# A change to a kernel

A Trainium2 kernel in Tile for eight cores. Each change is traced through the code before it is run; then its result is given, and at the end why.

## The inputs

From the reference program:

~~~python
D_MODEL = 2048
BATCH = 1
SEQ = 256
DEPTH = 2
N_META = 16
GRID_W = 64
GLA_HEADS = 4
GLA_DK = 128
GLA_DV = 256
GLA_RANK = 16
GLA_TAU = 16.0
GLA_CHUNK = 64
NA_HEADS = 16
NA_DH = 64
NA_WIN_H = 8
NA_WIN_W = 16
NA_QB = 16
NA_KB = 32
D_FF = 4 * D_MODEL
DEEPNORM_ALPHA = (2 * DEPTH) ** 0.25
DEEPNORM_BETA = (8 * DEPTH) ** -0.25
LN_EPS = 1e-5
MIX_WIDTH = GLA_HEADS * GLA_DV + NA_HEADS * NA_DH
PROJ_SIZES = (GLA_HEADS * GLA_DK, GLA_HEADS * GLA_DK, GLA_HEADS * GLA_DV, GLA_HEADS * GLA_DV,
              2 * GLA_RANK, NA_HEADS * NA_DH, NA_HEADS * NA_DH, NA_HEADS * NA_DH)
kernel_name = "hybrid_gla_natten_deepnorm_encoder"
_drawn_inputs = setup_float32
def setup_float32(seed: int = 0) -> dict:
    key = jax.random.key(0)
    ks = jax.random.split(key, 14)
    nrm = jax.random.normal
    f32 = jnp.float32
    p_total = sum(PROJ_SIZES)
    return {
        "x": nrm(ks[0], (BATCH, SEQ, D_MODEL), f32),
        "meta": nrm(ks[1], (N_META, D_MODEL), f32),
        "w_in": nrm(ks[2], (DEPTH, D_MODEL, p_total), f32) * D_MODEL ** -0.5,
        "gla_w_up": nrm(ks[3], (DEPTH, 2, GLA_RANK, GLA_HEADS * GLA_DK), f32) * GLA_RANK ** -0.5,
        "gla_b_up": 0.1 * nrm(ks[4], (DEPTH, 2, GLA_HEADS * GLA_DK), f32),
        "gla_norm_w": 1.0 + 0.02 * nrm(ks[5], (DEPTH, GLA_DV), f32),
        "na_rel_bias": 0.1 * nrm(ks[6], (DEPTH, NA_HEADS, 2 * NA_WIN_H - 1, 2 * NA_WIN_W - 1), f32),
        "w_out": nrm(ks[7], (DEPTH, MIX_WIDTH, D_MODEL), f32) * (MIX_WIDTH ** -0.5 * DEEPNORM_BETA),
        "ln1_w": 1.0 + 0.02 * nrm(ks[8], (DEPTH, D_MODEL), f32),
        "ln1_b": 0.02 * nrm(ks[9], (DEPTH, D_MODEL), f32),
        "w_ff1": nrm(ks[10], (DEPTH, D_MODEL, D_FF), f32) * D_MODEL ** -0.5,
        "w_ff2": nrm(ks[11], (DEPTH, D_FF, D_MODEL), f32) * (D_FF ** -0.5 * DEEPNORM_BETA),
        "ln2_w": 1.0 + 0.02 * nrm(ks[12], (DEPTH, D_MODEL), f32),
        "ln2_b": 0.02 * nrm(ks[13], (DEPTH, D_MODEL), f32),
    }
def setup_float32(seed=0):
    import zlib
    import numpy as np
    out = dict(_drawn_inputs(seed))
    spreads = {}
    factors = {'gla_b_up': 6.293, 'gla_norm_w': 8.0, 'na_rel_bias': 8.0}
    for name, (base, spread) in spreads.items():
        noise = np.random.default_rng([zlib.crc32(name.encode()), seed]).standard_normal(out[name].shape)
        drawn = base * np.exp(spread * noise) if base else spread * noise
        out[name] = __import__('jax').numpy.asarray(drawn.astype(out[name].dtype))
    for name, factor in factors.items():
        out[name] = (out[name] * factor).astype(out[name].dtype)
    return out
def setup_inputs():
    return {k: jnp.asarray(v).astype(jnp.bfloat16) for k, v in setup_float32(0).items()}
~~~

## The kernel

This version passes the check below. Parts that the changes do not touch are left out, as marked.

~~~python
from concourse import mybir, bass
AX = ("core_a", "core_b", "hbm")
NC8 = 8
T = 272
TP = 274
NM = 16
D = 2048
KT = 16
DEPTH = 2
ALPHA = (2 * DEPTH) ** 0.25
EPS = 1e-5
NEG = -30000.0
LEVELS = [32, 64, 128, 256]
def input_shard_spec():
    return {
        "x": (None, None, AX),
        "meta": (None, AX),
        "gla_w_up": (None, None, None, ("core_b", "hbm")),
        "gla_b_up": (None, None, ("core_b", "hbm")),
        "na_rel_bias": (None, ("core_b", "hbm"), None, None),
        "w_out": (None, None, AX),
        "w_ff1": (None, None, AX),
        "w_ff2": (None, AX, None),
    }
def mk(ap, off, dims):
    return bass.AP(ap.tensor, ap.offset + off, [list(ap.ap[0])] + [list(d) for d in dims])
def kernel(tc, ins, outs):
    nc = tc.nc
    bf = mybir.dt.bfloat16
    f32 = mybir.dt.float32
    u16 = mybir.dt.uint16
    ACT = mybir.ActivationFunctionType
    OP = mybir.AluOpType
    AXX = mybir.AxisListType.X
    G = [list(range(NC8))]
    V, S, P, PE, SY = nc.vector, nc.scalar, nc.gpsimd, nc.tensor, nc.sync
    out = outs[0]
    with (
# ... lines 39 to 46 left out
        tc.tile_pool(name="dr", bufs=1, space=bass.MemoryType.DRAM) as drp,
    ):
        S.preload_act_table_set("natural_log_exp_and_others")
        gpid = nc.partition_id()
# ... lines 51 to 60 left out
        xtok = cp.tile([128, 2, 256], bf, name="xtok")
        mtok = cp.tile([16, 256], bf, name="mtok")
        SY.dma_start(out=xtok[:], in_=ins["x"][0].rearrange("(a p) d -> p a d", p=128))
        SY.dma_start(out=mtok[:], in_=ins["meta"][:, :])
        ident = cp.tile([128, 128], bf, name="ident")
        P.memset(ident[:], 1.0)
        P.affine_select(out=ident[:], in_=ident[:], pattern=[[1, 128]], compare_op=OP.is_equal, fill=0.0, base=0, channel_multiplier=-1)
        prow = cp.tile([32, 128], bf, name="prow")
        lrow = cp.tile([128, 128], bf, name="lrow")
        wup = cp.tile([32, DEPTH, 2, 128], bf, name="wup")
# ... lines 71 to 74 left out
        S.dma_start(out=prow[16:20, :], in_=ins["gla_norm_w"][:, :].rearrange("l (j p) -> (l j) p", p=128))
        S.dma_start(out=prow[20:24, :], in_=ins["gla_b_up"][:, :, :].rearrange("l z p -> (l z) p"))
        def coll(outs_, n):
            return tc.collective(replica_groups=G, shared_outs=outs_, sems=n)
        def after(inst, prev):
            tc.add_manual_dep(inst.ins, prev.ins.name, mybir.DependencyInfo(mybir.DependencyClass.NoSync, mybir.DependencyReason.DATA), reason="order")
        def warm(n, rhs, prev=None):
            for _ in range(n):
                wps = pn.tile([128, 512], f32, name="wps", tag="pn")
                w = PE.matmul(wps[:], lhsT=ident[:], rhs=rhs, start=True, stop=True)
                if prev is not None:
                    after(w, prev)
                prev = w
        def send(cc, i, dst, src, pattern="R p f -> S p R f", kind="repeat"):
            inc = cc.remote_dma_broadcast_einops(dst, src, remote_sem=cc.sems[i], **{kind: pattern})
            cc.wait_inc(cc.sems[i], inc, acquire=[dst])
        hT = ap.tile([128, KT, TP], bf, name="hT")
        ex = ap.tile([128, 16, T], bf, name="ex", tag="ex")
        hown = ap.tile([128, 2, T], f32, name="hown")
        h0 = t1.tile([128, 2, T], bf, name="h0", tag="zb")
        with coll([hT[:]], 1) as cc:
            for j in range(2):
                pt = pa.tile([128, T], bf, name="pt", tag="pa")
                f = slice(128 * j, 128 * j + 128)
                PE.transpose(pt[:, 16:144], xtok[:, 0, f], ident[:])
                PE.transpose(pt[:, 144:272], xtok[:, 1, f], ident[:])
                mpt = PE.transpose(pt[:, 0:16], mtok[:, f], ident[0:16, 0:16])
                hcp = (V.tensor_copy if j else S.copy)(h0[:, j, :], pt[:])
                (S.copy if j else V.tensor_copy)(hown[:, j, :], pt[:])
            send(cc, 0, mk(hT[:], 0, [[2 * TP, 8], [TP, 2], [1, T]]), h0[:], "R p j f -> S p R j f")
            trig0 = cc.triggers[-1]
            warm(9, xtok[:].rearrange("p a d -> p (a d)"), mpt)
        NCOL = 800
        SEG = {"lr": (0, 32), "C": (32, 128), "D": (160, 128), "A": (288, 256), "B": (544, 256)}
        UNITS = {"lr": (0, 32), "C": (32, 128), "D": (160, 128), "A0": (288, 128), "A1": (416, 128), "B0": (544, 128), "B1": (672, 128)}
        UN = list(UNITS)
        def gate(dma, inst):
            if inst is not None:
                tc.add_manual_dep(dma.ins, inst.ins.name, mybir.DependencyInfo(mybir.DependencyClass.Sync, mybir.DependencyReason.DATA), reason="pace")
        def chunks_win(l, slot_tag, halves):
            wt = wp.tile([128, KT, NCOL], bf, name=f"win{l}", tag=slot_tag)
# ... lines 116 to 119 left out
            for n, (o, w) in SEG.items():
                c = col[n]
                nh = 1 if n == "lr" else halves
                st = KT // nh
                for h in range(nh):
                    ks = slice(h * st, h * st + st)
                    src = wsrc[:, ks, c:c + w] if isinstance(c, int) else wsrc[:, ks, bass.ds(c, w)]
                    todo.append((wt[:, ks, o:o + w], src))
            return todo
        def chunks_wout(l):
            wt = wp.tile([128, KT, 256], bf, name=f"wout{l}", tag=f"wout{l}")
            wout[l] = wt
            src = ins["w_out"][l].rearrange("(kt p) c -> p kt c", p=128)
            return [(wt[:, k:k + 8, :], src[:, k:k + 8, :]) for k in range(0, KT, 8)]
        def chunks_ff1(l, tag):
            wt = wp.tile([128, KT, 1024], bf, name=f"ff1{l}", tag=tag)
            wff1[l] = wt
            src = ins["w_ff1"][l].rearrange("(kt p) c -> p kt c", p=128)
            return [(wt[:, k:k + 8, c:c + 256], src[:, k:k + 8, c:c + 256]) for c in range(0, 1024, 256) for k in (0, 8)]
        def chunks_ff2(l, tag):
            wt = wp.tile([128, 8, 2048], bf, name=f"ff2{l}", tag=tag)
            wff2[l] = wt
            src = ins["w_ff2"][l].rearrange("(kt p) c -> p kt c", p=128)
            return [(wt[:, k:k + 1, :], src[:, k:k + 1, :]) for k in range(8)]
        def pump(todo, n, inst=None):
            for _ in range(min(n, len(todo))):
                o, i = todo.pop(0)
                d = SY.dma_start(out=o, in_=i)
                gate(d, inst)
# ... lines 149 to 154 left out
        def bias_load(l):
            bt = cp.tile([128, 4, 6, 64], bf, name=f"bt{l}", tag="bt")
            bts[l] = bt
            base = ins["na_rel_bias"][:, :, :, :]
            todo = []
            for half in range(2):
                src = bass.AP(base.tensor, base.offset + l * 1860 + (5 - half) * 31 - 48, [[1, 64], [465, 4], [31, 6], [1, 64]])
                for h in range(4):
                    sh = bass.AP(src.tensor, src.offset + 465 * h, [[1, 64], [31, 6], [1, 64]])
                    todo.append((bt[64 * half:64 * half + 64, h], sh))
            return todo
# ... lines 166 to 171 left out
        LN = ("ln1_w", "ln1_b", "ln2_w", "ln2_b")
# ... lines 173 to 175 left out
        ones_b = cp.tile([128, 1], bf, name="ones_b")
        V.memset(ones_b[:], 1.0)
        lnc = cp.tile([8, 128], bf, name="lnc")
        V.memset(lnc[:], 1.0 / D)
        lnm = cp.tile([8, 128], bf, name="lnm")
        V.memset(lnm[:], -1.0 / D)
        epsc = cp.tile([128, 1], f32, name="epsc")
        V.memset(epsc[:], EPS)
        msm = cp.tile([128, 128], bf, name="msm")
        V.memset(msm[:], 1.0 / 256)
        flip = cp.tile([128, 128], bf, name="flip")
# ... lines 187 to 189 left out
        mdiag = cp.tile([128, 4, 128], bf, name="mdiag")
# ... lines 191 to 197 left out
        wmask = cp.tile([128, 64], bf, name="wmask")
        P.memset(wmask[:], 3.0e38)
        for half in range(2):
            pr = slice(64 * half, 64 * half + 64)
            P.affine_select(out=wmask[pr, 0:48], in_=wmask[pr, 0:48], pattern=[[1, 48]], compare_op=OP.is_ge, fill=NEG, base=-55, channel_multiplier=1)
            P.affine_select(out=wmask[pr, 16:64], in_=wmask[pr, 16:64], pattern=[[-1, 48]], compare_op=OP.is_ge, fill=NEG, base=70 - 16, channel_multiplier=-1)
        def bias_mask(l):
            btv = bts[l][:].rearrange("p a b c -> p (a b) c")
            V.tensor_tensor(out=btv, in0=btv, in1=mk(wmask[:], 0, [[0, 24], [1, 64]]), op=OP.min)
        k0 = cp.tile([128, 2, T], bf, name="k0")
        q0 = cp.tile([128, 2, T], bf, name="q0")
        P.memset(k0[:], 0.0)
        P.memset(q0[:], 0.0)
        td = cp.tile([128, 4, 128], bf, name="td")
        tt = cp.tile([16, 2, 16], bf, name="tt")
        P.memset(td[:], 0.0)
        P.memset(tt[:], 0.0)
        C = cp.tile([128, 2 * (T + 1)], f32, name="C")
        V.memset(C[:], 0.0)
        ga = cp.tile([128, 5, 2, 17], f32, name="ga")
        V.memset(ga[:], 0.0)
        onesT = cp.tile([128, 1], f32, name="onesT")
        V.memset(onesT[:], 1.0)
        def lncol(which, l, j):
            return pown[:, 2 * which + l, j:j + 1]
        pp = pa.tile([128, 32], bf, name="pp", tag="pa")
        PE.transpose(pp[:], prow[:], ident[0:32, 0:32])
        pcol = cp.tile([128, 32], f32, name="pcol")
        V.tensor_copy(pcol[:], pp[:])
        id2 = cp.tile([2, 2], f32, name="id2")
# ... lines 228 to 230 left out
        q_ff10 = chunks_ff1(0, "s2")
        pump(q_ff10, 4, hcp)
        st_rx = ap.tile([8, 2, 2, T], bf, name="st_rx")
        def layernorm(cc, z, which, l, lo):
            n = T - lo
            zb = t1.tile([128, 2, T], bf, name="zb", tag="zb")
            sq = t1.tile([128, 2, T], bf, name="sq", tag="sq")
            V.tensor_copy(zb[:, :, lo:], z[:, :, lo:])
            S.activation(out=sq[:, :, lo:], in_=z[:, :, lo:], func=ACT.Square)
            st = ap.tile([1, 2, 2, T], bf, name="st", tag="lg")
            for i, src in enumerate((zb, sq)):
                ps = pa.tile([128, 512], f32, name="ps_st", tag="pa")
                for j in range(2):
                    PE.matmul(ps[0:1, 0:n], lhsT=ones_b[:], rhs=src[:, j, lo:], start=(j == 0), stop=(j == 1))
                S.copy(st[:, 0, i, lo:], ps[0:1, 0:n])
                V.tensor_tensor(out=st[:, 1, i, lo:], in0=ps[0:1, 0:n], in1=st[:, 0, i, lo:], op=OP.subtract)
            send(cc, 1, st_rx[:, :, :, lo:].rearrange("p h a f -> p (h a) f"), st[:, :, :, lo:].rearrange("p h a f -> p (h a) f"), "R p a f -> S (R p) a f")
            mu = pa.tile([128, 512], f32, name="mu", tag="pa")
            e2 = pa.tile([128, 512], f32, name="e2", tag="pa")
            for h in range(2):
                PE.matmul(mu[:, 0:n], lhsT=lnc[:], rhs=st_rx[:, h, 0, lo:], start=(h == 0), stop=(h == 1))
            for h in range(2):
                PE.matmul(e2[:, 0:n], lhsT=lnc[:], rhs=st_rx[:, h, 1, lo:], start=(h == 0), stop=(h == 1))
            msq = t1.tile([128, T], f32, name="msq", tag="rm")
            rstd = t1.tile([128, T], f32, name="rstd", tag="rstd")
            S.activation(out=msq[:, 0:n], in_=mu[:, 0:n], func=ACT.Square)
            V.scalar_tensor_tensor(out=rstd[:, 0:n], in0=e2[:, 0:n], scalar=EPS, in1=msq[:, 0:n], op0=OP.add, op1=OP.subtract)
            V.tensor_scalar(out=rstd[:, 0:n], in0=rstd[:, 0:n], scalar1=EPS, scalar2=None, op0=OP.max)
            S.activation(out=rstd[:, 0:n], in_=rstd[:, 0:n], func=ACT.Ln)
            S.activation(out=rstd[:, 0:n], in_=rstd[:, 0:n], func=ACT.Exp, scale=-0.5)
            zc = ap.tile([128, 2, T], f32, name="zc", tag="xg")
            for j in range(2):
                V.tensor_tensor(out=zc[:, j, 0:n], in0=z[:, j, lo:], in1=mu[:, 0:n], op=OP.subtract)
                V.tensor_tensor(out=zc[:, j, 0:n], in0=zc[:, j, 0:n], in1=rstd[:, 0:n], op=OP.mult)
                V.tensor_scalar(out=hown[:, j, lo:], in0=zc[:, j, 0:n], scalar1=lncol(2 * which, l, j), scalar2=lncol(2 * which + 1, l, j), op0=OP.mult, op1=OP.add)
            hb = t1.tile([128, 2, T], bf, name="hb", tag="zb")
            S.copy(hb[:, :, lo:], hown[:, :, lo:])
            dst8 = mk(hT[:], lo, [[2 * TP, 8], [TP, 2], [1, n]])
            send(cc, 3, dst8, hb[:, :, lo:], "R p j f -> S p R j f")
        negmu = ap.tile([128, T], f32, name="negmu")
        rstd_ = ap.tile([128, T], f32, name="rstd_")
        lnv = ap.tile([128, T], f32, name="lnv")
        def ln_send(cc, i, z, j, which, l, lo):
            n = T - lo
            zw = tp.tile([128, T], bf, name="zw")
            S.activation(out=zw[:, 0:n], in_=z[:, j, lo:], func=ACT.Copy, scale=lncol(2 * which, l, j))
            send(cc, i, mk(hT[:], j * TP + lo, [[2 * TP, 8], [1, n]]), zw[:, 0:n])
            if j == 0:
                stt["zb"] = t1.tile([128, 2, T], bf, name="zb", tag="zb")
                stt["sq"] = t1.tile([128, 2, T], bf, name="sq", tag="sq")
            V.tensor_copy(stt["zb"][:, j, lo:], z[:, j, lo:])
            S.activation(out=stt["sq"][:, j, lo:], in_=z[:, j, lo:], func=ACT.Square)
        stt = {}
        def ln_stats(cc, i, z, which, l, lo):
            n = T - lo
            st = ap.tile([1, 2, 2, T], bf, name="st", tag="lg")
            for si, src in enumerate((stt["zb"], stt["sq"])):
                ps = pa.tile([128, 512], f32, name="ps_st", tag="pa")
                for j in range(2):
                    mst = PE.matmul(ps[0:1, 0:n], lhsT=ones_b[:], rhs=src[:, j, lo:], start=(j == 0), stop=(j == 1))
                S.copy(st[:, 0, si, lo:], ps[0:1, 0:n])
                V.tensor_tensor(out=st[:, 1, si, lo:], in0=ps[0:1, 0:n], in1=st[:, 0, si, lo:], op=OP.subtract)
            send(cc, i, st_rx[:, :, :, lo:].rearrange("p h a f -> p (h a) f"), st[:, :, :, lo:].rearrange("p h a f -> p (h a) f"), "R p a f -> S (R p) a f")
            return mst
        def ln_fin(z, which, l, lo, rows):
            n = T - lo
            mu = pa.tile([128, 512], f32, name="mu", tag="pa")
            e2 = pa.tile([128, 512], f32, name="e2", tag="pa")
            for h in range(2):
                PE.matmul(mu[:, 0:n], lhsT=lnm[:], rhs=st_rx[:, h, 0, lo:], start=(h == 0), stop=(h == 1))
            for h in range(2):
                PE.matmul(e2[:, 0:n], lhsT=lnc[:], rhs=st_rx[:, h, 1, lo:], start=(h == 0), stop=(h == 1))
            S.copy(negmu[:, lo:], mu[:, 0:n])
            msq = t1.tile([128, T], f32, name="msq", tag="rm")
            S.activation(out=msq[:, lo:], in_=mu[:, 0:n], func=ACT.Square)
            V.scalar_tensor_tensor(out=lnv[:, lo:], in0=e2[:, 0:n], scalar=EPS, in1=msq[:, lo:], op0=OP.add, op1=OP.subtract)
            V.tensor_scalar(out=lnv[:, lo:], in0=lnv[:, lo:], scalar1=EPS, scalar2=None, op0=OP.max)
            S.activation(out=lnv[:, lo:], in_=lnv[:, lo:], func=ACT.Ln)
            S.activation(out=rstd_[:, lo:], in_=lnv[:, lo:], func=ACT.Exp, scale=-0.5)
            if rows:
                sd = t1.tile([2, T], f32, name="sd", tag="rm")
                S.activation(out=sd[:], in_=lnv[0:2, :], func=ACT.Exp, scale=0.5)
                V.tensor_scalar(out=sd[:], in0=sd[:], scalar1=id2[:, 1:2], scalar2=None, op0=OP.mult)
                V.scalar_tensor_tensor(out=mr[:], in0=negmu[0:2, :], scalar=id2[:, 0:1], in1=sd[:], op0=OP.mult, op1=OP.add)
            for j in range(2):
                P.tensor_tensor(out=hown[:, j, lo:], in0=z[:, j, lo:], in1=negmu[:, lo:], op=OP.add)
                P.tensor_tensor(out=hown[:, j, lo:], in0=hown[:, j, lo:], in1=rstd_[:, lo:], op=OP.mult)
                P.tensor_scalar(out=hown[:, j, lo:], in0=hown[:, j, lo:], scalar1=lncol(2 * which, l, j), scalar2=lncol(2 * which + 1, l, j), op0=OP.mult, op1=OP.add)
        mr = cp.tile([2, T], bf, name="mr")
        def set_wb(which, l):
            for i in range(2):
                c = (2 * which + i) * 32 + 16 * l
                V.tensor_copy(hT[:, :, T + i], wcol[:, c:c + 16])
        for l in range(DEPTH):
            last = l == DEPTH - 1
            lo = NM if last else 0
            nt = T - lo
            W = win[l]
            yo = ap.tile([128, 2, T], bf, name="yo")
            zin = None if l == 0 else z2
            def proj(name):
                o, w = UNITS[name]
                ps = pm.tile([128, 512], f32, name="ps_proj", tag="pm")
                for k in range(KT):
                    PE.matmul(ps[0:w, 0:T], lhsT=W[:, k, o:o + w], rhs=hT[:, k, 0:T], start=(k == 0), stop=(l == 0 and k == KT - 1))
                if l == 1 and name != "lr":
                    rank2(name, ps)
                return ps
            def rank2(name, ps):
                w = UNITS[name][1]
                PE.matmul(ps[0:w, 0:T], lhsT=cdr[:, UN.index(name), 0:w], rhs=mr[:], start=False, stop=True)
            def evac(dst, ps, scale=1.0, w=128):
                if l == 0:
                    S.activation(out=dst, in_=ps[0:w, 0:T], func=ACT.Copy, scale=scale)
                elif scale == 1.0:
                    V.tensor_tensor(out=dst, in0=ps[0:w, 0:T], in1=rstd_[0:w, :], op=OP.mult)
                else:
                    V.scalar_tensor_tensor(out=dst, in0=ps[0:w, 0:T], scalar=scale, in1=rstd_[0:w, :], op0=OP.mult, op1=OP.mult)
            with tc.If(gpid < 4, preferred_fallthrough_block=True) as cmp:
                if l:
                    ln_fin(zin, 1, 0, 0, True)
                ps_lr = proj("lr")
                ps_q = proj("C")
                if l == 1:
                    rank2("lr", ps_lr)
                lr = tp.tile([32, T], bf, name="lr")
                evac(lr[:], ps_lr, w=32)
                xg = ap.tile([128, 2, T], f32, name="xg", tag="xg")
                lg = ap.tile([128, 2, T], f32, name="lg", tag="lg")
                for z in range(2):
                    psg = pa.tile([128, 512], f32, name="psg", tag="pa")
                    PE.matmul(psg[:, 0:T], lhsT=wup[:, l, z, :], rhs=lr[:], start=True, stop=True)
                    i = 20 + 2 * l + z
                    V.tensor_scalar(out=lg[:, z, :], in0=psg[:, 0:T], scalar1=pcol[:, i:i + 1], scalar2=-80.0, op0=OP.add, op1=OP.max)
                    S.activation(out=lg[:, z, :], in_=lg[:, z, :], func=ACT.Exp, scale=-1.0)
                    S.activation(out=lg[:, z, :], in_=lg[:, z, :], func=ACT.Ln, bias=1.0)
                    V.tensor_scalar(out=xg[:, z, :], in0=psg[:, 0:T], scalar1=pcol[:, i:i + 1], scalar2=-159.0, op0=OP.add, op1=OP.max)
                for z in range(2):
                    V.scalar_tensor_tensor(out=lg[:, z, :], in0=lg[:, z, :], scalar=-1.0, in1=xg[:, z, :], op0=OP.mult, op1=OP.min)
                    V.tensor_tensor_scan(out=C[:, 273 * z + 1:273 * z + 273], data0=mk(onesT[:], 0, [[0, T]]), data1=lg[:, z, :], initial=0.0, op0=OP.mult, op1=OP.add)
                qq = ap.tile([128, T], bf, name="qq")
                evac(qq[:], ps_q, 128.0 ** -0.5)
                ps_k = proj("D")
                kk = ap.tile([128, T], bf, name="kk")
                evac(kk[:], ps_k)
                Ca = C[:]
                dg = tp.tile([128, 2, T], f32, name="arg", tag="arg")
                E = ap.tile([128, 4, T], bf, name="E")
# ... lines 379 to 386 left out
                gx = tp.tile([128, 5, 2, 17], f32, name="gx")
                S.activation(out=gx[:], in_=ga[:], func=ACT.Abs)
                gb = tp.tile([128, 5, 2, 17], bf, name="gb")
                S.activation(out=gb[:], in_=gx[:], func=ACT.Exp, scale=-1.0 / 16)
                qd = ap.tile([128, 2, T], bf, name="qd")
                kd = ap.tile([128, 2, T], bf, name="kd")
                V.tensor_tensor(out=qd[:], in0=E[:, 0:2, :], in1=mk(qq[:], 0, [[0, 2], [1, T]]), op=OP.mult)
                V.tensor_tensor(out=kd[:], in0=E[:, 2:4, :], in1=mk(kk[:], 0, [[0, 2], [1, T]]), op=OP.mult)
                kt_ = ap.tile([128, 4, 2, T], bf, name="kt_", tag="u")
                qt_ = ap.tile([128, 4, 2, T], bf, name="qt_", tag="stage")
# ... lines 397 to 409 left out
                FB = pn.tile([128, 4, 128], f32, name="FB", tag="pn")
# ... lines 411 to 414 left out
                A = [pa.tile([128, 512], f32, name=f"A{i}", tag="pa") for i in range(3)]
                for s in range(2):
                    o = 128 * s
                    for z in range(2):
                        K_, Q_ = kt_[:, 1, z], qt_[:, 1, z]
                        ko, qo = (0, 64) if z == 0 else (64, 0)
                        PE.matmul(A[s][ko:ko + 64, o + qo:o + qo + 64], lhsT=K_[:, o + ko:o + ko + 64], rhs=Q_[:, o + qo:o + qo + 64], start=True, stop=True)
                        K_, Q_ = kt_[:, 0, z], qt_[:, 0, z]
# ... lines 423 to 425 left out
                    for i in range(4):
                        for z in range(2):
                            K_, Q_ = k0[:, z], q0[:, z]
# ... lines 429 to 437 left out
                asb = ap.tile([128, 3, T], bf, name="asb", tag="asb")
# ... lines 439 to 442 left out
                vT = ap.tile([128, 2, T], bf, name="vT")
                for j in range(2):
                    evac(vT[:, j], proj(f"A{j}"))
                pv = pn.tile([128, 3, 256], bf, name="pv", tag="pn")
# ... lines 447 to 449 left out
                gvt = ap.tile([128, 3, 256], bf, name="gvt")
                V.tensor_copy(gvt[:, 0:2, :], pv[:, 0:2, :])
                S.copy(gvt[0:16, 2, :], pv[0:16, 2, :])
                ms = pn.tile([128, 512], f32, name="ms", tag="pn")
                pso = []
                for j in range(2):
                    jc = slice(128 * j, 128 * j + 128)
                    ps_o = pa.tile([128, 512], f32, name="ps_o", tag="pa")
# ... lines 458 to 466 left out
                    osq = tp.tile([128, T], bf, name="osq")
                    S.activation(out=osq[:], in_=ps_o[:, 0:T], func=ACT.Square)
                    PE.matmul(ms[:, 0:T], lhsT=msm[:], rhs=osq[:], start=(j == 0), stop=(j == 1))
                lr1 = ap.tile([128, 2, T], f32, name="lr1", tag="rmx")
                sr = ap.tile([128, 2, T], f32, name="sr")
                rr = ap.tile([128, 2, T], f32, name="rr")
                for j in range(2):
                    evac(rr[:, j], proj(f"B{j}"))
                    c = 16 + 2 * l + j
                    V.tensor_scalar(out=lr1[:, j], in0=rr[:, j], scalar1=-80.0, scalar2=None, op0=OP.max)
                    S.activation(out=lr1[:, j], in_=lr1[:, j], func=ACT.Exp, scale=-1.0)
                    S.activation(out=lr1[:, j], in_=lr1[:, j], func=ACT.Ln, bias=1.0)
                    P.tensor_scalar(out=rr[:, j], in0=rr[:, j], scalar1=pcol[:, c:c + 1], scalar2=None, op0=OP.mult)
                lms = t1.tile([128, T], f32, name="lms", tag="rstd")
                S.activation(out=lms[:], in_=ms[:, 0:T], func=ACT.Ln, bias=epsc[:])
                for j in range(2):
                    V.tensor_tensor(out=sr[:, j], in0=pso[j][:, 0:T], in1=rr[:, j], op=OP.mult)
                    V.scalar_tensor_tensor(out=lr1[:, j], in0=lms[:], scalar=0.5, in1=lr1[:, j], op0=OP.mult, op1=OP.add)
                    S.activation(out=lr1[:, j], in_=lr1[:, j], func=ACT.Exp, scale=-1.0)
                    V.tensor_tensor(out=yo[:, j], in0=sr[:, j], in1=lr1[:, j], op=OP.mult)
                warm(7, td[:].rearrange("p a b -> p (a b)"))
            with cmp.Else():
                if l:
                    ln_fin(zin, 1, 0, 0, True)
                bias_mask(l)
                bt = bts[l]
                nk = ap.tile([128, 2, T], bf, name="nk", tag="kd")
                nq = ap.tile([128, 2, T], bf, name="nq", tag="qd")
                nvt = ap.tile([128, 3, 256], bf, name="nvt", tag="gvt")
                pem = ap.tile([16, 4, 16], bf, name="pem")
                pes = []
                def softmax(sp, dst, np_, n):
                    nmx = tp.tile([128, 1], f32, name="nmx")
                    V.tensor_reduce(out=nmx[0:np_], in_=sp[0:np_, 0:n], axis=AXX, op=OP.max, negate=True)
                    sm = tp.tile([128, 1], f32, name="sm")
                    S.activation(out=dst, in_=sp[0:np_, 0:n], func=ACT.Exp, bias=nmx[0:np_], accum_out=sm[0:np_])
                    V.reciprocal(sm[0:np_], sm[0:np_])
                    V.tensor_scalar(out=dst, in0=dst, scalar1=sm[0:np_], scalar2=None, op0=OP.mult)
                for j in range(2):
                    evac(nk[:, j], proj("CD"[j]))
                if l == 0:
                    for j in range(2):
                        evac(nq[:, j], proj(f"A{j}"), 0.125)
                for j in range(2):
                    if l:
                        evac(nq[:, j], proj(f"A{j}"), 0.125)
                    pe4 = ap.tile([128, 2, 2, T], bf, name=f"pe{j}", tag=("rr", "rmx")[j])
                    pes.append(pe4)
                    for hh in range(2):
                        pr = slice(64 * hh, 64 * hh + 64)
                        for qt in range(2):
                            sp = pa.tile([128, 512], f32, name="sp", tag="pa")
                            PE.matmul(sp[:, 0:T], lhsT=nq[pr, j, 16 + 128 * qt:144 + 128 * qt], rhs=nk[pr, j, :], start=True, stop=False)
                            bsl = bt[:, 2 * j + hh, 2 - 2 * qt:6 - 2 * qt, :].rearrange("p a b -> p (a b)")
                            PE.matmul(sp[:, 16:T], lhsT=flip[:], rhs=bsl, start=False, stop=True)
                            softmax(sp, pe4[:, hh, qt], 128, T)
                        if not last:
                            sp = pa.tile([128, 512], f32, name="spm", tag="pa")
                            PE.matmul(sp[0:16, 0:16], lhsT=nq[pr, j, 0:16], rhs=nk[pr, j, 0:16], start=True, stop=True)
                            softmax(sp, pem[:, 2 * j + hh], 16, 16)
                pts = [ap.tile([128, 2, 3, T], bf, name=f"pts{j}", tag=("stage", "pts1")[j]) for j in range(2)]
                def ptrans(j, hh):
                    pT = pn.tile([128, 3, T], bf, name="pT", tag="pn")
                    for qt in range(2):
                        for i, (c0, cn) in enumerate(((16, 128), (144, 128), (0, 16))):
                            PE.transpose(pT[0:cn, i, 16 + 128 * qt:144 + 128 * qt], pes[j][:, hh, qt, c0:c0 + cn], ident[:])
                    if not last:
                        PE.transpose(pT[0:16, 2, 0:16], pem[:, 2 * j + hh], ident[0:16, 0:16])
                    V.tensor_copy(pts[j][:, hh, 0, 16:], pT[:, 0, 16:])
                    S.copy(pts[j][:, hh, 1, 16:], pT[:, 1, 16:])
                    V.tensor_copy(pts[j][0:16, hh, 2, lo:], pT[0:16, 2, lo:])
                for j in range(2):
                    nvT = tp.tile([128, T], bf, name="nvT")
                    evac(nvT[:], proj(f"B{j}"))
                    pv = pm.tile([128, 3, 128], bf, name="pvn", tag="pm")
                    PE.transpose(pv[:, 0, :], nvT[:, 16:144], ident[:])
                    PE.transpose(pv[:, 1, :], nvT[:, 144:272], ident[:])
                    PE.transpose(pv[0:16, 2, :], nvT[:, 0:16], ident[:])
                    vc = slice(128 * j, 128 * j + 128)
                    S.copy(nvt[:, 0:2, vc], pv[:, 0:2, :])
                    S.copy(nvt[0:16, 2, vc], pv[0:16, 2, :])
                yn = []
                def yhead(j, hh):
                    if hh == 0:
                        yn.append(pa.tile([128, 512], f32, name="ynps", tag="pa"))
                    pr = slice(64 * hh, 64 * hh + 64)
                    vr = slice(128 * j + 64 * hh, 128 * j + 64 * hh + 64)
                    PE.matmul(yn[j][pr, lo:T], lhsT=nvt[0:16, 2, vr], rhs=pts[j][0:16, hh, 2, lo:], start=True, stop=False)
                    for i in range(2):
                        PE.matmul(yn[j][pr, 16:T], lhsT=nvt[:, i, vr], rhs=pts[j][:, hh, i, 16:], start=False, stop=(i == 1))
                    if hh == 1:
                        S.copy(yo[:, j, lo:], yn[j][:, lo:T])
                ptrans(0, 0)
                ptrans(0, 1)
                yhead(0, 0)
                ptrans(1, 0)
                yhead(0, 1)
                ptrans(1, 1)
                yhead(1, 0)
                yhead(1, 1)
            if l == 0:
                pl = pa.tile([128, 128], bf, name="pl", tag="pa")
                PE.transpose(pl[:], lrow[:], ident[:])
                wcol = cp.tile([128, 128], bf, name="wcol")
                V.tensor_copy(wcol[:], pl[:])
                pown = cp.tile([128, 8, 2], f32, name="pown")
                V.tensor_copy(pown[:], wcol[:].rearrange("p (a f) -> p a f", f=16)[:, :, bass.ds(pid2, 2)])
            with coll([ex[:], hT[:], st_rx[:]], 5) as cc:
                for j in range(2):
                    send(cc, j, mk(ex[:], j * T + lo, [[2 * T, 8], [1, nt]]), yo[:, j, lo:])
                if l == 0:
                    pump(q_ff10, 99, cc.triggers[-1])
                set_wb(0, l)
                z1 = ap.tile([128, 2, T], f32, name="z1", tag="z")
                pmix = [pm.tile([128, 512], f32, name="ps_mix", tag="pm") for _ in range(2)]
                for par in range(2):
                    for j in range(2):
                        for k in range(par, 16, 2):
                            mm = PE.matmul(pmix[j][:, 0:nt], lhsT=wout[l][:, k, 128 * j:128 * j + 128], rhs=ex[:, k, lo:], start=(k == 0), stop=(k == 15))
                            if l == 0 and j == 0 and k == 0:
                                q_pre = chunks_ff2(0, "s3")
                                pump(q_pre, 2, mm)
                        if par:
                            V.scalar_tensor_tensor(out=z1[:, j, lo:], in0=hown[:, j, lo:], scalar=ALPHA, in1=pmix[j][:, 0:nt], op0=OP.mult, op1=OP.add)
                            ln_send(cc, 2 + j, z1, j, 0, l, lo)
                mst = ln_stats(cc, 4, z1, 0, l, lo)
                warm(4, td[:].rearrange("p a b -> p (a b)"), mst)
                ln_fin(z1, 0, l, lo, False)
            u = ap.tile([128, 8, T], bf, name="u", tag="u")
            def ff1_mm(ps, m, k):
                return PE.matmul(ps[:, 0:nt + 2], lhsT=wff1[l][:, k, 128 * m:128 * m + 128], rhs=hT[:, k, lo:], start=(k == 0), stop=(k == KT - 1))
            pre = [pm.tile([128, 512], f32, name="ps_ff1", tag="pm") for _ in range(2)]
            for m in range(8):
# ... lines 600 to 603 left out
                ps = pre[m] if m < 2 else pm.tile([128, 512], f32, name="ps_ff1", tag="pm")
                for k in (range(KT) if m > 1 else range(1, KT, 2)):
                    mm = ff1_mm(ps, m, k)
                    if k < 2 and (m < 2 or k == 0):
                        if l == 0:
                            if m == 0:
                                q_pre.extend(chunks_win(1, "s1", 2))
                                q_pre.extend(chunks_wout(1))
                            if m == 1:
                                pump(bias_load(1), 99, mm)
                            pump(q_pre, 2 if m > 1 else 0, mm)
                cd = tp.tile([128, 2], f32, name="cd")
                V.tensor_copy(cd[:], ps[:, nt:nt + 2])
                rl = tp.tile([128, T], f32, name="rl", tag="arg")
# ... lines 618 to 621 left out
            with coll([ex[:], hT[:], st_rx[:]], 4 if last else 5) as cc:
                stg = ap.tile([128, 2, 8, T], bf, name="stg", tag="stage")
                z2 = ap.tile([128, 2, T], f32, name="z2", tag="z")
                def sum_piece(j):
                    ps = pm.tile([128, 512], f32, name="ps_sum", tag="pm")
                    for r in range(8):
                        PE.matmul(ps[:, 0:nt], lhsT=ident[:], rhs=ex[:, 8 * j + r, lo:], start=(r == 0), stop=(r == 7))
                    V.scalar_tensor_tensor(out=z2[:, j, lo:], in0=hown[:, j, lo:], scalar=ALPHA, in1=ps[:, 0:nt], op0=OP.mult, op1=OP.add)
                    if not last:
                        ln_send(cc, 1 + 2 * j, z2, j, 1, l, lo)
                for j in range(2):
                    for r in range(8):
                        ft = 2 * r + j
                        ps = pm.tile([128, 512], f32, name="ps_ff2", tag="pm")
# ... lines 636 to 649 left out
                if not last:
                    cdr = cp.tile([2, 7, 128], bf, name="cdr")
                    cdc = cp.tile([128, 14], bf, name="cdc")
                    pcd = pa.tile([128, 14], f32, name="pcd", tag="pa")
                    for ui, (o, w) in enumerate(UNITS.values()):
                        for k in range(KT):
                            mc = PE.matmul(pcd[0:w, 2 * ui:2 * ui + 2], lhsT=win[1][:, k, o:o + w], rhs=mk(wcol[:], 64 + 16 * l + k, [[32, 2]]), start=(k == 0), stop=(k == KT - 1))
                            if ui == 0 and k == 0:
                                after(mc, mmf)
                    V.tensor_copy(cdc[0:32, 0:2], pcd[0:32, 0:2])
                    V.tensor_copy(cdc[:, 2:14], pcd[:, 2:14])
                    pcr = pa.tile([2, 7, 128], bf, name="pcr", tag="pa")
                    for ui, (o, w) in enumerate(UNITS.values()):
                        PE.transpose(pcr[:, ui, 0:w], cdc[0:w, 2 * ui:2 * ui + 2], ident[0:w, 0:w])
                    V.tensor_copy(cdr[:, 0, 0:32], pcr[:, 0, 0:32])
                    V.tensor_copy(cdr[:, 1:4], pcr[:, 1:4])
                    S.copy(cdr[:, 4:7], pcr[:, 4:7])
                sum_piece(1)
                if last:
                    layernorm(cc, z2, 1, l, lo)
                else:
                    mst = ln_stats(cc, 4, z2, 1, l, lo)
                    warm(8, td[:].rearrange("p a b -> p (a b)"), mst)
                    trig1 = cc.triggers[-1]
                    pump(q_pre + chunks_ff1(1, "s2"), 99, trig1)
                    pump(chunks_ff2(1, "s3"), 99, trig1)
        for qt in range(2):
            ob = ap.tile([128, D], bf, name="ob", tag="stage" if qt == 0 else "ex")
            for g in range(0, KT, 8):
                po = pa.tile([128, 8, 128], bf, name="po", tag="pa")
                for i in range(8):
                    PE.transpose(po[:, i, :], hT[:, g + i, 16 + 128 * qt:144 + 128 * qt], ident[:])
                if g == 0:
                    V.tensor_copy(ob[:, 0:1024], po[:].rearrange("p a b -> p (a b)"))
                else:
                    S.copy(ob[:, 1024:2048], po[:].rearrange("p a b -> p (a b)"))
            SY.dma_start(out=out[0, 128 * qt:128 * qt + 128, :], in_=ob[:])
~~~

## The check

Each version is built for the chip and then run in the instruction-level simulator with its race detector on. The run must end, and the outputs must be finite and agree with the reference within bounds. A version can fail by a data race, a semaphore race, a deadlock, NaN or inf, wrong values, a read of memory that it has not written, or a refusal by the build. The simulator fills memory that was never written with NaN and refuses most reads of bytes that still belong to an earlier tile. Tile gives a tile its slot at its first write; tiles of one tag take their slots in the order in which the code first writes them, while other ready work may be reordered; a deadlock over slots is found when the kernel is built.

## Change 1, to the kernel above

~~~diff
--- before.py
+++ after.py
@@ -103,7 +103,6 @@
                 (S.copy if j else V.tensor_copy)(hown[:, j, :], pt[:])
             send(cc, 0, mk(hT[:], 0, [[2 * TP, 8], [TP, 2], [1, T]]), h0[:], "R p j f -> S p R j f")
             trig0 = cc.triggers[-1]
-            warm(9, xtok[:].rearrange("p a d -> p (a d)"), mpt)
         NCOL = 800
         SEG = {"lr": (0, 32), "C": (32, 128), "D": (160, 128), "A": (288, 256), "B": (544, 256)}
         UNITS = {"lr": (0, 32), "C": (32, 128), "D": (160, 128), "A0": (288, 128), "A1": (416, 128), "B0": (544, 128), "B1": (672, 128)}
@@ -321,6 +320,18 @@
             for i in range(2):
                 c = (2 * which + i) * 32 + 16 * l
                 V.tensor_copy(hT[:, :, T + i], wcol[:, c:c + 16])
+        class InOrder:
+            def __init__(self, eng):
+                self.eng, self.last = eng, None
+            def __getattr__(self, name):
+                f = getattr(self.eng, name)
+                def call(*a, **k):
+                    inst = f(*a, **k)
+                    if self.last is not None:
+                        after(inst, self.last)
+                    self.last = inst
+                    return inst
+                return call
         for l in range(DEPTH):
             last = l == DEPTH - 1
             lo = NM if last else 0
@@ -346,9 +357,11 @@
                     V.tensor_tensor(out=dst, in0=ps[0:w, 0:T], in1=rstd_[0:w, :], op=OP.mult)
                 else:
                     V.scalar_tensor_tensor(out=dst, in0=ps[0:w, 0:T], scalar=scale, in1=rstd_[0:w, :], op0=OP.mult, op1=OP.mult)
-            with tc.If(gpid < 4, preferred_fallthrough_block=True) as cmp:
+            with tc.If(gpid < 4, preferred_fallthrough_block=False) as cmp:
                 if l:
                     ln_fin(zin, 1, 0, 0, True)
+                else:
+                    warm(2, xtok[:].rearrange("p a d -> p (a d)"))
                 ps_lr = proj("lr")
                 ps_q = proj("C")
                 if l == 1:
@@ -486,6 +499,9 @@
                     V.tensor_tensor(out=yo[:, j], in0=sr[:, j], in1=lr1[:, j], op=OP.mult)
                 warm(7, td[:].rearrange("p a b -> p (a b)"))
             with cmp.Else():
+                engines = PE, V, S
+                PE, V, S = (InOrder(x) for x in engines)
+                warm(9 if l == 0 else 5, xtok[:].rearrange("p a d -> p (a d)"))
                 if l:
                     ln_fin(zin, 1, 0, 0, True)
                 bias_mask(l)
@@ -494,37 +510,59 @@
                 nq = ap.tile([128, 2, T], bf, name="nq", tag="qd")
                 nvt = ap.tile([128, 3, 256], bf, name="nvt", tag="gvt")
                 pem = ap.tile([16, 4, 16], bf, name="pem")
-                pes = []
-                def softmax(sp, dst, np_, n):
+                pes = [ap.tile([128, 2, 2, T], bf, name=f"pe{j}", tag=("rr", "rmx")[j]) for j in range(2)]
+                pts = [ap.tile([128, 2, 3, T], bf, name=f"pts{j}", tag=("stage", "pts1")[j]) for j in range(2)]
+                def score(i):
+                    j, hh, qt = i // 4, i // 2 % 2, i % 2
+                    pr = slice(64 * hh, 64 * hh + 64)
+                    sp = pa.tile([128, 512], f32, name="sp", tag="pa")
+                    PE.matmul(sp[:, 0:T], lhsT=nq[pr, j, 16 + 128 * qt:144 + 128 * qt], rhs=nk[pr, j, :], start=True, stop=False)
+                    bsl = bt[:, 2 * j + hh, 2 - 2 * qt:6 - 2 * qt, :].rearrange("p a b -> p (a b)")
+                    PE.matmul(sp[:, 16:T], lhsT=flip[:], rhs=bsl, start=False, stop=True)
                     nmx = tp.tile([128, 1], f32, name="nmx")
-                    V.tensor_reduce(out=nmx[0:np_], in_=sp[0:np_, 0:n], axis=AXX, op=OP.max, negate=True)
+                    V.tensor_reduce(out=nmx[:], in_=sp[:, 0:T], axis=AXX, op=OP.max, negate=True)
                     sm = tp.tile([128, 1], f32, name="sm")
-                    S.activation(out=dst, in_=sp[0:np_, 0:n], func=ACT.Exp, bias=nmx[0:np_], accum_out=sm[0:np_])
-                    V.reciprocal(sm[0:np_], sm[0:np_])
-                    V.tensor_scalar(out=dst, in0=dst, scalar1=sm[0:np_], scalar2=None, op0=OP.mult)
-                for j in range(2):
-                    evac(nk[:, j], proj("CD"[j]))
-                if l == 0:
-                    for j in range(2):
-                        evac(nq[:, j], proj(f"A{j}"), 0.125)
-                for j in range(2):
-                    if l:
-                        evac(nq[:, j], proj(f"A{j}"), 0.125)
-                    pe4 = ap.tile([128, 2, 2, T], bf, name=f"pe{j}", tag=("rr", "rmx")[j])
-                    pes.append(pe4)
-                    for hh in range(2):
-                        pr = slice(64 * hh, 64 * hh + 64)
-                        for qt in range(2):
-                            sp = pa.tile([128, 512], f32, name="sp", tag="pa")
-                            PE.matmul(sp[:, 0:T], lhsT=nq[pr, j, 16 + 128 * qt:144 + 128 * qt], rhs=nk[pr, j, :], start=True, stop=False)
-                            bsl = bt[:, 2 * j + hh, 2 - 2 * qt:6 - 2 * qt, :].rearrange("p a b -> p (a b)")
-                            PE.matmul(sp[:, 16:T], lhsT=flip[:], rhs=bsl, start=False, stop=True)
-                            softmax(sp, pe4[:, hh, qt], 128, T)
-                        if not last:
-                            sp = pa.tile([128, 512], f32, name="spm", tag="pa")
-                            PE.matmul(sp[0:16, 0:16], lhsT=nq[pr, j, 0:16], rhs=nk[pr, j, 0:16], start=True, stop=True)
-                            softmax(sp, pem[:, 2 * j + hh], 16, 16)
-                pts = [ap.tile([128, 2, 3, T], bf, name=f"pts{j}", tag=("stage", "pts1")[j]) for j in range(2)]
+                    S.activation(out=pes[j][:, hh, qt], in_=sp[:, 0:T], func=ACT.Exp, bias=nmx[:], accum_out=sm[:])
+                    return pes[j][:, hh, qt], sm
+                def norm(u_):
+                    dst, sm = u_
+                    V.reciprocal(sm[:], sm[:])
+                    V.tensor_scalar(out=dst, in0=dst, scalar1=sm[:], scalar2=None, op0=OP.mult)
+                def scores(ids, prev):
+                    for i in ids:
+                        cur = score(i)
+                        if prev is not None:
+                            norm(prev)
+                        prev = cur
+                    return prev
+                def values(j, ps):
+                    nvT = tp.tile([128, T], bf, name="nvT")
+                    evac(nvT[:], ps)
+                    return nvT
+                def vtrans(j, nvT):
+                    pv = pm.tile([128, 3, 128], bf, name="pvn", tag="pm")
+                    PE.transpose(pv[:, 0, :], nvT[:, 16:144], ident[:])
+                    PE.transpose(pv[:, 1, :], nvT[:, 144:272], ident[:])
+                    PE.transpose(pv[0:16, 2, :], nvT[:, 0:16], ident[:])
+                    vc = slice(128 * j, 128 * j + 128)
+                    S.copy(nvt[:, 0:2, vc], pv[:, 0:2, :])
+                    S.copy(nvt[0:16, 2, vc], pv[0:16, 2, :])
+                def meta_scores():
+                    spm = pa.tile([128, 512], f32, name="spm", tag="pa")
+                    mv = spm[0:16, 0:64].rearrange("p (h k) -> p h k", h=4)
+                    for h in range(4):
+                        pr = slice(64 * (h % 2), 64 * (h % 2) + 64)
+                        PE.matmul(spm[0:16, 16 * h:16 * h + 16], lhsT=nq[pr, h // 2, 0:16], rhs=nk[pr, h // 2, 0:16], start=True, stop=True)
+                    mm4 = t1.tile([16, 4], f32, name="mm4")
+                    V.tensor_reduce(out=mm4[:], in_=mv, axis=AXX, op=OP.max)
+                    me = t1.tile([16, 4, 16], f32, name="me")
+                    V.tensor_tensor(out=me[:], in0=mv, in1=mk(mm4[:], 0, [[1, 4], [0, 16]]), op=OP.subtract)
+                    S.activation(out=me[:], in_=me[:], func=ACT.Exp)
+                    return mm4, me
+                def meta_norm(mm4, me):
+                    V.tensor_reduce(out=mm4[:], in_=me[:], axis=AXX, op=OP.add)
+                    V.reciprocal(mm4[:], mm4[:])
+                    V.tensor_tensor(out=pem[:], in0=me[:], in1=mk(mm4[:], 0, [[1, 4], [0, 16]]), op=OP.mult)
                 def ptrans(j, hh):
                     pT = pn.tile([128, 3, T], bf, name="pT", tag="pn")
                     for qt in range(2):
@@ -535,16 +573,6 @@
                     V.tensor_copy(pts[j][:, hh, 0, 16:], pT[:, 0, 16:])
                     S.copy(pts[j][:, hh, 1, 16:], pT[:, 1, 16:])
                     V.tensor_copy(pts[j][0:16, hh, 2, lo:], pT[0:16, 2, lo:])
-                for j in range(2):
-                    nvT = tp.tile([128, T], bf, name="nvT")
-                    evac(nvT[:], proj(f"B{j}"))
-                    pv = pm.tile([128, 3, 128], bf, name="pvn", tag="pm")
-                    PE.transpose(pv[:, 0, :], nvT[:, 16:144], ident[:])
-                    PE.transpose(pv[:, 1, :], nvT[:, 144:272], ident[:])
-                    PE.transpose(pv[0:16, 2, :], nvT[:, 0:16], ident[:])
-                    vc = slice(128 * j, 128 * j + 128)
-                    S.copy(nvt[:, 0:2, vc], pv[:, 0:2, :])
-                    S.copy(nvt[0:16, 2, vc], pv[0:16, 2, :])
                 yn = []
                 def yhead(j, hh):
                     if hh == 0:
@@ -556,6 +584,22 @@
                         PE.matmul(yn[j][pr, 16:T], lhsT=nvt[:, i, vr], rhs=pts[j][:, hh, i, 16:], start=False, stop=(i == 1))
                     if hh == 1:
                         S.copy(yo[:, j, lo:], yn[j][:, lo:T])
+                for j in range(2):
+                    evac(nk[:, j], proj("CD"[j]))
+                evac(nq[:, 0], proj("A0"), 0.125)
+                evac(nq[:, 1], proj("A1"), 0.125)
+                prev = scores(range(0, 3), None)
+                nv0 = values(0, proj("B0"))
+                prev = scores(range(3, 6), prev)
+                nv1 = values(1, proj("B1"))
+                vtrans(0, nv0)
+                prev = scores(range(6, 8), prev)
+                if not last:
+                    mt = meta_scores()
+                norm(prev)
+                vtrans(1, nv1)
+                if not last:
+                    meta_norm(*mt)
                 ptrans(0, 0)
                 ptrans(0, 1)
                 yhead(0, 0)
@@ -564,6 +608,7 @@
                 ptrans(1, 1)
                 yhead(1, 0)
                 yhead(1, 1)
+                PE, V, S = engines
             if l == 0:
                 pl = pa.tile([128, 128], bf, name="pl", tag="pa")
                 PE.transpose(pl[:], lrow[:], ident[:])
@@ -575,7 +620,7 @@
                 for j in range(2):
                     send(cc, j, mk(ex[:], j * T + lo, [[2 * T, 8], [1, nt]]), yo[:, j, lo:])
                 if l == 0:
-                    pump(q_ff10, 99, cc.triggers[-1])
+                    pump(q_ff10, 2, cc.triggers[-1])
                 set_wb(0, l)
                 z1 = ap.tile([128, 2, T], f32, name="z1", tag="z")
                 pmix = [pm.tile([128, 512], f32, name="ps_mix", tag="pm") for _ in range(2)]
@@ -583,14 +628,15 @@
                     for j in range(2):
                         for k in range(par, 16, 2):
                             mm = PE.matmul(pmix[j][:, 0:nt], lhsT=wout[l][:, k, 128 * j:128 * j + 128], rhs=ex[:, k, lo:], start=(k == 0), stop=(k == 15))
-                            if l == 0 and j == 0 and k == 0:
-                                q_pre = chunks_ff2(0, "s3")
-                                pump(q_pre, 2, mm)
                         if par:
                             V.scalar_tensor_tensor(out=z1[:, j, lo:], in0=hown[:, j, lo:], scalar=ALPHA, in1=pmix[j][:, 0:nt], op0=OP.mult, op1=OP.add)
                             ln_send(cc, 2 + j, z1, j, 0, l, lo)
                 mst = ln_stats(cc, 4, z1, 0, l, lo)
                 warm(4, td[:].rearrange("p a b -> p (a b)"), mst)
+                if l == 0:
+                    q_pre = chunks_ff2(0, "s3")
+                    pump(q_ff10, 99, cc.triggers[-1])
+                    pump(q_pre, 2, cc.triggers[-1])
                 ln_fin(z1, 0, l, lo, False)
             u = ap.tile([128, 8, T], bf, name="u", tag="u")
             def ff1_mm(ps, m, k):
@@ -669,7 +715,6 @@
                     layernorm(cc, z2, 1, l, lo)
                 else:
                     mst = ln_stats(cc, 4, z2, 1, l, lo)
-                    warm(8, td[:].rearrange("p a b -> p (a b)"), mst)
                     trig1 = cc.triggers[-1]
                     pump(q_pre + chunks_ff1(1, "s2"), 99, trig1)
                     pump(chunks_ff2(1, "s3"), 99, trig1)
~~~

### Trace

1. The hunks, in order.
 - Opening collective: `warm(9, ..., mpt)` goes (tag pn).
 - `InOrder`: a new class that wraps an engine and calls `after(inst, self.last)` for each call.
 - `preferred_fallthrough_block` True to False; `warm(2, xtok)` in the If branch at l=0.
 - Else: `PE, V, S` become `InOrder` objects; `warm(9 or 5, xtok)`.
 - Else: `pes` and `pts` are named first; `softmax` becomes `score`, `norm`, `scores`; new `values`, `vtrans`, `meta_scores`, `meta_norm` (pa tile `spm`, t1 tiles `mm4`, `me`).
 - Else: a new call order, then `PE, V, S = engines`.
 - `pump(q_ff10, 99)` becomes 2; the ff2 chunks and the rest of ff1 move behind `ln_stats`.
 - `warm(8)` after the last `ln_stats` of l=0 goes.

2. Removed warms. Their `wps` tiles are written by `PE.matmul` and read by nobody. `mpt` is left as an unused name. The added ones read `xtok`, loaded by `SY.dma_start(out=xtok[:], ...)` and only read afterwards; out is [128, 512] f32, 2048 bytes, one bank. Closed.

3. Does rebinding reach the helpers? `PE`, `V`, `S` are locals of `kernel`, and `warm`, `proj`, `evac`, `ln_fin` and `bias_mask` close over them, so they see the wrappers inside Else. `PE, V, S = engines` is still inside Else, before `pl`, so the layer l=1 If sees plain engines again. `last` starts at None, so no edge crosses out of the block. In `warm`, the edge between consecutive matmuls is recorded twice, to the same pair and in the same direction, which adds no cycle. The calls need a returned object with `.ins`; the kernel uses that for `tensor_copy`, `matmul` and `transpose`. For the others the printed lines do not show it.

4. Can the forced order deadlock over slots? Take the scores: `score(1)` writes a new `sm` before `norm` of 0 has read the old one. With a single slot, the Exp of 1 on S would wait for `V.tensor_scalar` of 0; that sits on V behind `tensor_reduce` of 1, which needs PE, and `V.reciprocal` of 0. No cycle. With `nvT`, `nv1` is written before `vtrans(0, nv0)`. With one slot, the evac would wait for the transposes of `nv0`; those follow `proj("B1")` on PE and need a pm bank for `pvn` beside the held `ps_proj`. Two pm tiles are live in `pmix`, so pm has at least two slots. No cycle. In pa, each `sp` is released by its Exp; then `spm`; then `yn[0]` and `yn[1]`, one after the other. In pn, one `pT` at a time. The pool sizes are in left-out lines, but nothing here needs more than one or two at a time.

5. Is every probability normalised? Trips: `scores(range(0,3), None)` runs score 0, then 1 with norm 0, then 2 with norm 1, returning 2. `range(3,6)` norms 2, 3, 4 and returns 5. `range(6,8)` norms 5, 6 and returns 7, and `norm(prev)` does 7. All eight slices of `pes` are scaled before `ptrans(0, 0)`. Tile orders the reads after them as tracked dependencies. Indices: i=5 gives j=1, hh=0, qt=1, which is right.

6. `meta_scores`, l=0 only. Operand checks: `tensor_reduce` on `mv` [16,4,16] from PSUM gives [16,4]; the subtract has one PSUM input and one SBUF input, `mk(mm4[:], 0, [[1, 4], [0, 16]])`, legal by the Trainium skill's PSUM page, which allows a VectorE instruction one PSUM tensor input. `meta_norm` rewrites `mm4` after the subtract has read it. All is f32 until `pem`. Values agree with a per-head softmax. The growth in t1 is under 300 data bytes per slot.

7. The four matmuls into `spm`: `PE.matmul(spm[0:16, 16 * h:16 * h + 16], lhsT=nq[pr, h // 2, 0:16], ..., start=True, stop=True)`, with `pr = slice(64 * (h % 2), ...)`. Does the repeated start harm? Each start clears the written bits of the bank in quadrant 0, not the data, and nothing accumulates afterwards. h=0 fills columns 0-15, h=1 16-31, h=2 32-47, h=3 48-63. The data would stand.

8. The same lines by rows of the array. For h=0, `pr` is 0:64; for h=1, 64:128; h=2 is 0:64 again; h=3 is 64:128. So h=0 and h=1 are two different row tiles, both writing partitions 0-15 of one 2 KiB bank. The Trainium skill's PSUM page says that different row tiles may not access one PSUM bank at the same time and that software must synchronise them; its TensorE page says that matmuls on different row groups run concurrently, starting a few nanoseconds apart. What orders h=0 before h=1? Only the queue and the `InOrder` NoSync edge, which carries no wait. Tile gives two TensorE instructions queue order alone, sufficient except across row tiles. Starting in order and finishing in order still leaves both streams writing at once. Nothing closes this.

9. Did the old code meet it? There each head drew its own `spm` tile from pa, so the two row tiles wrote different live banks or were separated by the release of a bank. In `score`, the second matmul (`flip`) uses all 128 rows, so it overlaps the first's row group. In `yhead`, rows 0-15 come first and then all 128, likewise overlapping. Only `meta_scores` puts disjoint row tiles into one bank.

10. Pumps. `q_ff10` has 8 chunks: 4 are pumped early, then 2, the rest by `pump(q_ff10, 99, ...)` before ff1 (left-out lines may take some). `q_pre` is now assigned after `ln_stats`, still before `q_pre.extend` at m=0. Its gate is the trigger of the statistics send, which depends on none of these loads. The loads of `s3` and `s2` are complete by tracked dependency before their matmuls.

11. Weighing. The order, normalisation, slots and loads hold on the printed lines. The fault is the pair h=0 and h=1 (and h=2, h=3) in `spm`: two row tiles writing one bank and quadrant with no semaphore between them, in the Else branch of layer 0. The expected first failure is a PSUM bank conflict reported as a race. What could spare it is a simulator that treats TensorE writes as serial, in which case the values would come out right.

Verdict before the run: it fails with a data race (chance of passing: 35 in 100).

### Result

The version failed with a data race.

~~~text
concourse.bass_interp.WorkerRaceCondition: Worker process crashed during simulation: 5 (exit code 1), 6 (exit code 1), 7 (exit code 1), 8 (exit code 1)
Worker 5 raised bass_rust.PsumBankConflict: PSUM bank conflict (core 4): PE WRITE(spm_802) and the earlier PE WRITE(spm_802) both use PSUM bank 4, partitions 0-31, and nothing orders them: the earlier instruction is PE instruction #264 and engine PE is only synchronized with PE instructions through #216. PSUM collision: two Tensor Engine matmuls from different row tiles (stationary operands at SBUF partitions 0 and 64, tiling mode 64x32) write the same PSUM bank quadrant (partitions 0-15 and 0-15) without ordering. The PE array runs different row tiles of one tiling mode concurrently; on trn2  [cut]
Prior Instruction I-803 :  PE Matmult wait:S[Activation_88]>=17 out=[dt.float32@spm_802_set:[[512, 16], [1, 16]]] in=[dt.bfloat16@nk_608_set:[[544, 64], [1, 16]], dt.bfloat16@nq_609_set:[[544, 64], [1, 16]]] start_tensor_calc=True stop_tensor_calc=True tile_size=(64, 32) tile_position=(0, 0) ldweights=False  layer=timed_kernel
Current Instruction I-804 :  PE Matmult out=[dt.float32@spm_802_set+16:[[512, 16], [1, 16]]] in=[dt.bfloat16@nk_608_set+34816:[[544, 64], [1, 16]], dt.bfloat16@nq_609_set+34816:[[544, 64], [1, 16]]] start_tensor_calc=True stop_tensor_calc=True tile_size=(64, 32) tile_position=(64, 0) ldweights=False  layer=timed_kernel
Prior Instruction Traceback:
File "kernel.py", line 598, in kernel
mt = meta_scores()
File "kernel.py", line 555, in meta_scores
PE.matmul(spm[0:16, 16 * h:16 * h + 16], lhsT=nq[pr, h // 2, 0:16], rhs=nk[pr, h // 2, 0:16], start=True, stop=True)
File "kernel.py", line 329, in call
inst = f(*a, **k)
~~~

## Trying a fix

Step 8 found this fault. Worker 5's message names its first pair: I-803 is h=0 at tile_position (0, 0), I-804 is h=1 at (64, 0), both writing bank 4 of spm_802, partitions 0-15. Each row tile needs a bank of its own.

~~~diff
--- before.py
+++ after.py
@@ -549,13 +549,15 @@
                     S.copy(nvt[0:16, 2, vc], pv[0:16, 2, :])
                 def meta_scores():
-                    spm = pa.tile([128, 512], f32, name="spm", tag="pa")
-                    mv = spm[0:16, 0:64].rearrange("p (h k) -> p h k", h=4)
-                    for h in range(4):
-                        pr = slice(64 * (h % 2), 64 * (h % 2) + 64)
-                        PE.matmul(spm[0:16, 16 * h:16 * h + 16], lhsT=nq[pr, h // 2, 0:16], rhs=nk[pr, h // 2, 0:16], start=True, stop=True)
+                    spm = [pa.tile([128, 512], f32, name=f"spm{hh}", tag="pa") for hh in range(2)]
+                    for hh in range(2):
+                        pr = slice(64 * hh, 64 * hh + 64)
+                        for j in range(2):
+                            PE.matmul(spm[hh][0:16, 16 * j:16 * j + 16], lhsT=nq[pr, j, 0:16], rhs=nk[pr, j, 0:16], start=True, stop=True)
                     mm4 = t1.tile([16, 4], f32, name="mm4")
-                    V.tensor_reduce(out=mm4[:], in_=mv, axis=AXX, op=OP.max)
                     me = t1.tile([16, 4, 16], f32, name="me")
-                    V.tensor_tensor(out=me[:], in0=mv, in1=mk(mm4[:], 0, [[1, 4], [0, 16]]), op=OP.subtract)
+                    for hh in range(2):
+                        mv = spm[hh][0:16, 0:32].rearrange("p (h k) -> p h k", h=2)
+                        V.tensor_reduce(out=mm4[:, 2 * hh:2 * hh + 2], in_=mv, axis=AXX, op=OP.max)
+                        V.tensor_tensor(out=me[:, 2 * hh:2 * hh + 2, :], in0=mv, in1=mk(mm4[:], 2 * hh, [[1, 2], [0, 16]]), op=OP.subtract)
                     S.activation(out=me[:], in_=me[:], func=ACT.Exp)
                     return mm4, me
@@ -570,5 +572,5 @@
                             PE.transpose(pT[0:cn, i, 16 + 128 * qt:144 + 128 * qt], pes[j][:, hh, qt, c0:c0 + cn], ident[:])
                     if not last:
-                        PE.transpose(pT[0:16, 2, 0:16], pem[:, 2 * j + hh], ident[0:16, 0:16])
+                        PE.transpose(pT[0:16, 2, 0:16], pem[:, 2 * hh + j], ident[0:16, 0:16])
                     V.tensor_copy(pts[j][:, hh, 0, 16:], pT[:, 0, 16:])
                     S.copy(pts[j][:, hh, 1, 16:], pT[:, 1, 16:])
~~~

Each spm tile now takes only one row tile, and two live tiles share no bank. Heads are stored as 2 * hh + j, and ptrans reads that index. Two pa banks are held at once; mu and e2 already need two, so a slot deadlock is unlikely. The remaining risk is a second fault behind the first, in the forced order or the moved loads, since the Else branch stopped before its end. Chance of passing: 77 in 100.

The patched version passed the check.

The run confirms the cause and that the pa pool can supply both banks; the second fault that the forecast allowed for did not appear. The patched version was not run on a chip. The patch cures the fault by giving each row tile its own bank, not by ordering the two row tiles; the printed lines do not show whether the second tile's first matmul waits for an earlier pa tile to be released. It gives up the single bank for four heads: a second pa bank is held, and the max and the subtract are each issued twice. The printed lines show no other place to mend.

## Why change 1 failed

The deciding rule, in the message and on the Trainium skill's PSUM page: different row tiles of one tiling mode may not write one bank and quadrant at the same time, and software must order them. Disjoint columns do not help. Before the change, a separate `spm` for each head kept the row tiles apart.

A chip would be harmed too: that page reports error 1004 for such writes at four or more fp32 columns per matmul, and here there are 16.

The trace in hindsight. The forecast before the first run was right. Steps 7 and 8 decided it: the first shows four writes into one bank, the second that h=0 and h=1 lie in different row groups with only queue order between them. Step 9 correctly names the old protection. Step 11's list of pairs is incomplete: h=1 and h=2 also lie in different row groups and follow each other in the same bank, and the patch separates them as well.

Step 11's doubt, whether the simulator treats TensorE writes as serial, is settled: its race detector does not for different row tiles of one tiling mode that write one bank and quadrant with nothing ordering them.

Steps 4 and 10 rested partly on left-out lines (pool sizes, and whatever else pumps `q_ff10`). The patched version keeps the call order and the pumps, and it passed, so the slot and load doubts did not come true there. Step 3's open point, whether every wrapped call returns an object with `.ins`, is settled as well, since that version keeps `InOrder`.

To carry over. When a change packs several small matmuls into one PSUM tile, compare the start partitions of their stationary operands: writes from disjoint row groups of one tiling mode into one bank and quadrant need a real wait or an explicit drain between them, or separate tiles, even when their columns are disjoint.
